# A change to a kernel

A Trainium2 kernel in Tile. Each change is traced through the code before it is run; then its result is given, and at the end why.

## The inputs

From the reference program:

~~~python
D_MODEL = 1024
BATCH = 1
SEQ = 256
DEPTH = 2
DEC_BATCH = 1
DEC_SEQ = 1024
PAST_LEN = 512
GRID_W = 64
HEAD_DIM = 64
RET_HEADS = 4
RET_DK = 64
RET_DV = 64
RET_W = RET_HEADS * RET_DV
RET_CHUNK = 128
GQA_HEADS = 6
GQA_KV_HEADS = 2
GQA_GROUP = GQA_HEADS // GQA_KV_HEADS
GQA_W = GQA_HEADS * HEAD_DIM
MLA_HEADS = 6
MLA_NOPE = 64
MLA_ROPE = 32
MLA_V = 64
MLA_Q_RANK = 256
MLA_KV_RANK = 128
MLA_W = MLA_HEADS * MLA_V
MIX_W = RET_W + GQA_W + MLA_W
Q_BLOCK = 128
ROPE_THETA = 10000.0
EPS = 1e-6
IN_SPLITS = (RET_W, RET_W, RET_W,
             GQA_HEADS * HEAD_DIM, GQA_KV_HEADS * HEAD_DIM, GQA_KV_HEADS * HEAD_DIM,
             MLA_Q_RANK, MLA_KV_RANK, MLA_ROPE,
             MIX_W)
IN_W = sum(IN_SPLITS)
kernel_name = 'hybrid_retention_gqa_mla_prefix_dit'
f32 = jnp.float32
~~~

The reference program's inputs, by name, type and shape:

~~~text
x_prompt: float32 [1, 256, 1024]
x_sample: float32 [1, 1024, 1024]
state_ret: float32 [1, 2, 2, 4, 64, 64]
cache_gqa_k: float32 [1, 2, 512, 2, 64]
cache_gqa_v: float32 [1, 2, 512, 2, 64]
cache_mla_ckv: float32 [1, 2, 512, 128]
cache_mla_kpe: float32 [1, 2, 512, 32]
c: float32 [1, 1024]
c_ctx: float32 [1024]
norm_g: float32 [2, 1024]
w_ada: float32 [2, 1024, 3072]
b_ada: float32 [2, 3072]
w_in: float32 [2, 1024, 2848]
ret_decay_logit: float32 [2, 2, 4]
gqa_q_norm: float32 [2, 64]
gqa_k_norm: float32 [2, 64]
mla_q_norm: float32 [2, 256]
mla_kv_norm: float32 [2, 128]
w_uq: float32 [2, 256, 576]
w_ukv: float32 [2, 128, 768]
w_out: float32 [2, 1024, 1024]
final_norm: float32 [1024]
~~~

## The kernel

This version passes the check below. Parts that the changes do not touch are left out, as marked.

~~~python
import functools
import math
from itertools import chain
from contextlib import nullcontext, ExitStack
import numpy as np
import concourse.bass as bass
from concourse import mybir
F32 = mybir.dt.float32
F32R = mybir.dt.float32r
I32 = mybir.dt.int32
AF = mybir.ActivationFunctionType
ALU = mybir.AluOpType
AX = mybir.AxisListType
PSUM = bass.MemoryType.PSUM
P = 128
D = 1024
NL = 8
NT = 10
KC = 8
DEPTH = 2
NCH = 14
# ... lines 22 to 24 left out
Y_H = 256
GMAX = 288
# ... lines 27 to 39 left out
WR = 3
# ... lines 41 to 58 left out
SB = 4
SD = 2
OH = 1
RB = 6
YV = 1
LEAD = 3
RN = 2
RF = 1
P3 = 1
ZP = [1, 1, 1, 1]
LG = 6
PG = 3
# ... lines 71 to 79 stand in the diff
    nc = tc.nc
    ctx = ExitStack()
    enter = ctx.enter_context
    V, A, G, T = nc.vector, nc.scalar, nc.gpsimd, nc.tensor
    dma = nc.sync.dma_start
    pin = tc.keep_in_program_order
    (y_prompt, y_sample, new_state, new_gk, new_gv, new_ckv, new_kpe) = O
    s_x = tc.dram_tile([NT * P, D], F32, name="s_x")
    s_gT = [tc.dram_tile([D, NT * P], F32, name=f"s_gT{l}") for l in range(DEPTH)]
    s_rkv = [tc.dram_tile([NT * P, 512], F32, name=f"s_rkv{l}") for l in range(DEPTH)]
    s_kv = [tc.dram_tile([NT * P, 256], F32, name=f"s_kv{l}") for l in range(DEPTH)]
    s_qrT = [tc.dram_tile([NT * 192, P], F32, name=f"s_qrT{l}") for l in range(DEPTH)]
    s_gkT = [tc.dram_tile([NCH * 128, P], F32, name=f"s_gkT{l}") for l in range(DEPTH)]
    s_mk = [tc.dram_tile([384, NCH * P], F32, name=f"s_mk{l}") for l in range(DEPTH)]
    s_mv = [tc.dram_tile([6 * P, NCH * 64], F32, name=f"s_mv{l}") for l in range(DEPTH)]
    s_kpT = [tc.dram_tile([NCH * 32, P], F32, name=f"s_kpT{l}") for l in range(DEPTH)]
    s_mt = [tc.dram_tile([P, 512], F32, name=f"s_mt{l}") for l in range(DEPTH)]
    s_gate = [tc.dram_tile([2, D], F32, name=f"s_gate{l}") for l in range(DEPTH)]
    cst = enter(tc.tile_pool(name="cst", reuse_waits="tile", bufs=1))
    wp = enter(tc.tile_pool(name="wp", reuse_waits="tile", bufs=4))
    wr = enter(tc.tile_pool(name="wr", reuse_waits="tile", bufs=1))
    sm = enter(tc.tile_pool(name="sm", reuse_waits="tile", bufs=4))
    pp = enter(tc.tile_pool(name="pp", reuse_waits="tile", bufs=1, space=PSUM))
    ident = cst.tile([P, P], F32, name="ident")
    dma(ident, I["ident"])
    yxs = cst.tile([P, NT, D], F32, name="yx")
    yx = [yxs[:, t, :] for t in range(NT)]
    def yh(t):
        return yx[t][:, Y_H:].rearrange("p (i s c) -> p s i c", s=2, c=64)
    modT = [cst.tile([P, 24, 2], F32, name=f"modT{l}") for l in range(DEPTH)]
    Avec = [cst.tile([P, 2, KC], F32, name=f"Avec{l}") for l in range(DEPTH)]
    scT = cst.tile([P, KC, 2], F32, name="scT")
    biasT = [cst.tile([P, 24], F32, name=f"biasT{l}") for l in range(DEPTH)]
    normT = [cst.tile([P, KC], F32, name=f"normT{l}") for l in range(DEPTH)]
    eps = cst.tile([P, 1], F32, name="eps")
    V.memset(eps, EPS)
    def bank(tag):
        if tag == "o":
            return pp.tile([P, 512], F32, name=tag, tag=tag, bufs=1)
        if tag == "m":
            tag = "tp"
        bufs = {"acc": NACC, "tp": 7 - NACC}[tag]
        return pp.tile([P, 512], F32, name=tag, tag=tag, bufs=bufs)
    def up(offset):
        return tc.high_priority(offset=offset) if offset else nullcontext()
    def newton(ss, n, c, bufs=4):
        x = sm.tile([P, 8], F32, name="nwx", tag="nwx")[:, :n]
        y = sm.tile([P, 8], F32, name="nwy", tag="nwy")[:, :n]
        u = sm.tile([P, 8], F32, name="nwu", tag="nwu")[:, :n]
        V.tensor_scalar(x, ss, c, EPS, op0=ALU.mult, op1=ALU.add)
        V.tensor_scalar(u.bitcast(I32), x.bitcast(I32), 1, None, op0=ALU.arith_shift_right)
        V.tensor_scalar(y.bitcast(I32), u.bitcast(I32), -1.0, float(0x5F3759DF), op0=ALU.mult, op1=ALU.add)
        V.tensor_scalar(x, x, -0.5, None, op0=ALU.mult)
        for _ in range(3):
            if n == 1:
                V.scalar_tensor_tensor(u, y, y, x, op0=ALU.mult, op1=ALU.mult)
            else:
                V.tensor_tensor(u, y, y, op=ALU.mult)
                V.tensor_tensor(u, u, x, op=ALU.mult)
            V.scalar_tensor_tensor(y, u, 1.5, y, op0=ALU.add, op1=ALU.mult)
        return y
# ... lines 141 to 146 left out
        A.activation(y, ss, AF.Ln, bias=eps, scale=c)
        A.activation(y, y, AF.Exp, scale=-0.5)
# ... lines 149 to 159 left out
        V.scalar_tensor_tensor(y, u, 1.5, y, op0=ALU.add, op1=ALU.mult)
# ... lines 161 to 164 left out
        G.tensor_scalar(wh, raw, 1.0, 1.0, op0=ALU.mult, op1=ALU.mult)
        G.tensor_tensor(wl, raw, wh.bitcast(F32), op=ALU.subtract)
    def split_early(raw, hi, lo):
        A.copy(hi, raw)
        V.tensor_tensor(lo, raw, hi.bitcast(F32), op=ALU.subtract)
    def split_mixed(raw, hi, lo):
        G.tensor_scalar(hi, raw, 1.0, 1.0, op0=ALU.mult, op1=ALU.mult)
        V.tensor_tensor(lo, raw, hi.bitcast(F32), op=ALU.subtract)
    SPLITS = [split_w, split_early, split_mixed]
    class Weights:
        def __init__(self, blocks):
            self.p1, self.todo, self.ready = None, [(i % 2, b, g) for i, b in enumerate(blocks) for g in range(4)], []
        def pump(self, count=1):
            for _ in range(count):
                if not self.todo:
                    return
                odd, (w, segs, by_head), g = self.todo.pop(0)
                pool = self.p1 if odd else wr
                n = sum(b - a for a, b in segs)
                raw = wp.tile([P, 2, GMAX], F32, name="raw", tag="raw", bufs=3)
                o = 0
                for a, b in segs:
                    if by_head and g:
                        for s, r0 in enumerate((Y_H, Y_H + 384)):
                            dma(raw[64 * s:64 * s + 64, :, o:o + b - a],
                                w[r0 + (g - 1) * 128:r0 + g * 128, a:b].rearrange("(k p) c -> p k c", p=64))
                    else:
                        dma(raw[:, :, o:o + b - a], w[g * 256:(g + 1) * 256, a:b].rearrange("(k p) c -> p k c", p=P))
# ... lines 193 to 195 left out
                if len(segs) == 2 and n == 256:
                    for k in range(2):
                        split_w(raw[:, k, :n].rearrange("p (s i c) -> p i s c", s=2, i=2),
                                *[x[:, k, :n].rearrange("p (i s c) -> p i s c", s=2, i=2) for x in (wh, wl)])
                else:
                    split_w(raw[:, :, :n], wh[:, :, :n], wl[:, :, :n])
                self.ready.append((wh, wl, n))
        def take(self):
# ... lines 204 to 206 left out
            return [(h, l) for h, l, _ in g], g[0][2]
    BLOCKS = [(b, min(4, NT - b)) for b in range(0, NT, 4)]
    def act_of(acts, t):
        return [a[:, :, t % 4 * 128:(t % 4 + 1) * 128] for a in acts[t // 4]]
    def project(act, gran, n):
        ps = bank("acc")[:, :n]
        ah, al = act
        for k in range(KC):
# ... lines 215 to 218 left out
            T.matmul(ps, al[:, k, :], wh, start=False, stop=(k == KC - 1))
        return ps
    def silu_cond():
        rows = wp.tile([P, 128], F32, name="crow", tag="msb", bufs=1)
        dma(rows[0:8, :], I["c"].rearrange("o (k p) -> (o k) p", p=P))
        dma(rows[8:16, :], I["c_ctx"].rearrange("(k p) -> k p", p=P))
        ps = bank("m")
        T.transpose(ps[:, :16], rows[0:16, :], ident[0:16, 0:16])
        th = sm.tile([P, 16], F32, name="th16", tag="th16", bufs=1)
        A.activation(th, ps[:, :16], AF.Tanh, scale=0.5)
        V.tensor_scalar(th, th, 0.5, 0.5, op0=ALU.mult, op1=ALU.add)
        V.tensor_tensor(scT.rearrange("p k s -> p s k"), ps[:, :16].rearrange("p (s k) -> p s k", s=2),
                        th.rearrange("p (s k) -> p s k", s=2), op=ALU.mult)
    def ada_rows():
        rows = wp.tile([P, 128], F32, name="brow", tag="msb", bufs=1)
        for l in range(DEPTH):
            dma(rows[32 * l:32 * l + 24, :], I["b_ada"][l].rearrange("(k p) -> k p", p=P))
            dma(rows[32 * l + 24:32 * l + 32, :], I["norm_g"][l].rearrange("(k p) -> k p", p=P))
        ps = bank("m")
        T.transpose(ps[:, :32 * DEPTH], rows[0:32 * DEPTH, :], ident[0:32 * DEPTH, 0:32 * DEPTH])
        for l in range(DEPTH):
            V.tensor_copy(biasT[l], ps[:, 32 * l:32 * l + 24])
            V.tensor_copy(normT[l], ps[:, 32 * l + 24:32 * l + 32])
    def ada(l, ns, pool, bufs, tag, wait=1, lag=1, done=None):
        w = I["w_ada"][l]
        late = []
        parts = [pool.tile([P, 256], F32, name=f"part{i}", tag=f"part{i}", bufs=1) for i in range(2)]
        def finish(n, part):
            pt = bank("m")[:, :256]
            for c in range(2):
                T.transpose(pt[:, c * 128:(c + 1) * 128], part[:, c * 128:(c + 1) * 128], ident)
            m = modT[l][:, 2 * n:2 * n + 2, :]
            V.tensor_reduce(m, pt.rearrange("p (c j q) -> p c q j", c=2, q=32)[:, :, 0:2, :], axis=AX.X, op=ALU.add)
            V.tensor_tensor(m, m, biasT[l][:, 2 * n:2 * n + 2].unsqueeze(2).to_broadcast([P, 2, 2]), op=ALU.add)
            if 4 <= n < 8:
                ks = slice(2 * n - 8, 2 * n - 6)
                V.scalar_tensor_tensor(Avec[l][:, :, ks], m.rearrange("p k s -> p s k"), 1.0,
                                       normT[l][:, ks].unsqueeze(1).to_broadcast([P, 2, 2]), op0=ALU.add, op1=ALU.mult)
                if done is not None:
                    done(2 * n - 8)
        cond = pool.tile([P, KC, 32], F32, name="cond", bufs=1)
        G.memset(cond, 0.0)
        G.tensor_scalar(cond[:, :, 0:2], scT, 1.0, None, op0=ALU.mult)
        todo = [(n, g) for n in ns for g in range(4)]
        raws = []
        def load():
            while todo and len(raws) < bufs - 1:
                n, g = todo.pop(0)
                raw = pool.tile([P, 2, 256], F32, name="raw", tag="raw", bufs=bufs)
                dma(raw, w[g * 256:(g + 1) * 256, n * 256:(n + 1) * 256].rearrange("(k p) c -> p k c", p=P))
                raws.append(raw)
        load()
        for _ in range(wait):
            yield
        for x, n in enumerate(ns):
            ps = bank(tag)[:, :256]
            for g in range(4):
                raw = raws.pop(0)
                for kk in range(2):
                    k = 2 * g + kk
                    j = k % 4
                    T.matmul(ps[32 * j:32 * j + 32, :], cond[:, k, :],
                             raw[:, kk, :], start=(k < 4), stop=(k >= 4), tile_position=(0, 32 * j))
                load()
                yield
                if g == lag and late:
                    finish(*late.pop())
            part = parts[x % 2]
            (A.copy if x % 2 else V.tensor_copy)(part, ps)
            late.append((n, part))
        yield
        yield
        finish(*late.pop())
        yield
    def ada_gate(l):
        gT = sm.tile([P, 2, 8], F32, name="gT", tag="gT", bufs=1)
        V.tensor_copy(gT, modT[l][:, 16:24, :].rearrange("p k s -> p s k"))
        ps = bank("m")
        T.transpose(ps[:16, :128], gT.rearrange("p s k -> p (s k)"), ident)
# ... lines 298 to 300 left out
    def sum_sq(x, junk):
        ss = sm.tile([P, 1], F32, name="ss1", tag="ss1")
        A.activation(junk, x, AF.Square, accum_out=ss)
        return ss
    def sum4(sq):
        ss = sm.tile([P, 1], F32, name="ss1", tag="ss1")
        V.tensor_reduce(ss, sq, axis=AX.X, op=ALU.add)
        return ss
    def rstd_x(t, junk):
        return rsq(sum_sq(yx[t], junk), 1, 1.0 / D)
    def scale_x(t, rstd):
        V.tensor_scalar(yx[t], yx[t], rstd, None, op0=ALU.mult)
    def norm_x(t, junk):
        scale_x(t, rstd_x(t, junk))
    def phase_a(l, t, v, act, copy=A.copy):
        for half in range(2):
# ... lines 317 to 319 left out
            split_x(v, act, 4 * half, 4 * half + 4, copy)
    def transposed_x(t, half):
        pt = bank("tp")
        for c in range(4):
            k = half * 4 + c
            T.transpose(pt[:, c * 128:(c + 1) * 128], yx[t][:, k * 128:(k + 1) * 128], ident)
        return pt
    def modulated(l, t, k, pt, v):
        s = 0 if t < NL else 1
        src, dst = pt[:, k % 4 * 128:(k % 4 + 1) * 128], v[:, k * 128:(k + 1) * 128]
        if k in (0, 2, 4, 5, 6):
            A.activation(dst, src, AF.Identity, scale=Avec[l][:, s, k:k + 1], bias=modT[l][:, k, s:s + 1])
        else:
            V.tensor_scalar(dst, src, Avec[l][:, s, k:k + 1], modT[l][:, k, s:s + 1], op0=ALU.mult, op1=ALU.add)
    def pool_copy(o, i):
        G.tensor_scalar(o, i, 1.0, 1.0, op0=ALU.mult, op1=ALU.mult)
    def split_x(v, act, k0, k1, copy=A.copy):
        ah, al = [a[:, k0:k1, :] for a in act]
        vv = v[:, k0 * 128:k1 * 128].rearrange("p (k c) -> p k c", c=128)
        copy(ah, vv)
        V.tensor_tensor(al, vv, ah.bitcast(F32), op=ALU.subtract)
    def rope(dst, src, cos, sin, h, dim, pa, eng=None):
        qd = dim // 4
# ... lines 343 to 345 left out
        V.tensor_tensor(t1, src, cos.unsqueeze(1).to_broadcast([P, h, dim]), op=ALU.mult)
# ... lines 347 to 352 left out
        (eng or G).tensor_tensor(dst, t1, t2, op=ALU.add)
    def rows(t):
        return slice(t * P, (t + 1) * P)
# ... lines 356 to 366 left out
    def phase_b(l, p1, acts, ws, first, first_side, first_done, att):
# ... lines 368 to 385 left out
        for _ in first_side:
            pass
        first_done()
        adr = pa_ctx.enter_context(tc.tile_pool(name=f"adr{l}", reuse_waits="tile", bufs=1, side="right"))
        side = chain(rest_of_ada(adr, 3) if l == 0 else (), decay_masks(l, adr, 3), cache_keys(l, adr, 3))
        pa = pa_ctx.enter_context(tc.tile_pool(name=f"pa{l}", reuse_waits="tile", bufs=1, side="right"))
# ... lines 392 to 423 left out
        sub = sub_ctx.enter_context(tc.tile_pool(name=f"uq{l}", reuse_waits="tile", bufs=1, side="right"))
        uqh = sub.tile([P, 2, 576], F32R, name="uqh")
        uql = sub.tile([P, 2, 576], F32R, name="uql")
        for j in range(2):
            raw = wp.tile([P, 2, GMAX], F32, name="raw", tag="raw", bufs=3)
            dma(raw, I["w_uq"][l][:, j * 288:(j + 1) * 288].rearrange("(k p) c -> p k c", p=P))
            split_w(raw, uqh[:, :, j * 288:(j + 1) * 288], uql[:, :, j * 288:(j + 1) * 288])
        def cq_fn(t, ps):
            cqn = pa.tile([P, 256], F32, name="e0", tag="qn", bufs=2)
            rstd = rsq(sum_sq(ps, cqn), 1, 1.0 / 256)
# ... lines 434 to 454 left out
        def cq_up(t, ch, cl):
            qo = p1.tile([P, 256], F32, name="qo", tag="eo", bufs=3)[:, :192]
            for j in range(2):
                pq = bank("tp" if j else "m")[:, :288]
# ... lines 459 to 482 left out
        def kv_fn(t, ps):
# ... lines 484 to 487 left out
            rstd = rsq(sum_sq(ps[:, 128:256], junk), 1, 1.0 / 128)
# ... lines 489 to 510 left out
        def headnorm(ps):
# ... lines 512 to 514 left out
            ss = sm.tile([P, 4], F32, name="ss4", tag="ss4")
            V.tensor_reduce(ss, qn.rearrange("p (h d) -> p h d", h=4), axis=AX.X, op=ALU.add)
            rstd = rsq(ss, 4, 1.0 / 64)
# ... lines 518 to 543 left out
        def gqb_fn(t, ps):
            q4 = headnorm(ps)
            if t >= 2:
                gqa_transposed(*kos.pop(0))
# ... lines 548 to 550 left out
            if t >= NL:
                dma(new_gk[0, l].rearrange("t h d -> t (h d)")[crow(t), :], o)
            kos.append((t, o))
        kos = []
        def gqa_transposed(t, o):
            for i0, i1 in ((0, 4), (4, 6)):
                pt = bank("tp")
                for i in range(i0, i1):
                    T.transpose(pt[:, (i - i0) * 128:(i - i0 + 1) * 128], yx[t][:, Y_H + i * 128:Y_H + (i + 1) * 128], ident)
                if i1 == 6:
                    T.transpose(pt[:, 384:512], o, ident)
                A.copy(yx[t][:, Y_H + i0 * 128:Y_H + i1 * 128], pt[:, :(i1 - i0) * 128])
# ... lines 563 to 565 left out
        def z_blk(c, post):
            gran, _ = ws.take()
            for j in range(2):
                for b, m in BLOCKS:
                    n = m * 128
                    ps = bank("acc")[:, :n]
                    ah, al = acts[b // 4]
                    for k in range(KC):
                        if k == KC // 2 and m == 4:
# ... lines 575 to 578 left out
                        T.matmul(ps, wh, al[:, k, :], start=False, stop=(k == KC - 1))
                    for h in range(0, n, 256):
                        th = p1.tile([P, 256], F32, name="th", tag="th", bufs=2)
                        A.activation(th, ps[:, h:h + 256], AF.Tanh, scale=0.5)
                        o = p1.tile([P, 256], F32, name="eo", tag="eo", bufs=3)
                        V.scalar_tensor_tensor(o, th, 1.0, ps[:, h:h + 256], op0=ALU.add, op1=ALU.mult)
# ... lines 585 to 587 left out
        for fn in (rk_fn, rq_fn, cq_fn, kv_fn):
            blk(fn, post=side, posts=0 if fn is cq_fn else 1)
        sub_ctx.close()
        tab_ctx = ExitStack()
        tab = tab_ctx.enter_context(tc.tile_pool(name=f"gt{l}", reuse_waits="tile", bufs=1, side="right"))
        gw_q = weighted_rope(g_q, "q")
        gw_k = weighted_rope(g_k, "k")
        blk(gqa_fn, post=side)
        blk(gqb_fn, post=side, posts=PO)
        for _ in side:
            pass
        tab_ctx.close()
        pa_ctx.close()
        def aside():
# ... lines 602 to 611 stand in the diff
                if i % n == n - 1:
                    yield
        def lifted(g):
            while True:
                with up(OR):
                    if next(g, 0) == 0:
                        return
                yield
        more = lifted(aside())
        for c in range(4):
            z_blk(c, more)
        for _ in more:
            pass
# ... lines 625 to 630 stand in the diff
        dma(tmp[:, 0:n].rearrange("p (l a b) -> p l a b", l=DEPTH, a=2),
            I["ret_decay_logit"].unsqueeze(0).to_broadcast([P, DEPTH, 2, 4]))
        dma(tmp[:, n:n + 4], I["dect"])
        return tmp
    def decays(tmp):
        n = DEPTH * 8
        x, dect = tmp[:, 0:n], tmp[:, n:n + 4]
        ab, e, u, u2, p = [tmp[:, 32 + n * i:32 + n * (i + 1)] for i in range(5)]
        V.tensor_scalar(ab, x, -1.0, None, op0=ALU.mult)
        V.tensor_tensor(ab, ab, x, op=ALU.max)
        A.activation(e, ab, AF.Exp, scale=-1.0)
        V.tensor_scalar(u, e, 2.0, None, op0=ALU.add)
        V.reciprocal(u, u)
        V.tensor_tensor(u, u, e, op=ALU.mult)
        V.tensor_tensor(u2, u, u, op=ALU.mult)
        V.tensor_scalar(p, u2, 1.0 / 17, None, op0=ALU.mult)
        for k in (15, 13, 11, 9, 7, 5, 3):
            V.scalar_tensor_tensor(p, p, 1.0 / k, u2, op0=ALU.add, op1=ALU.mult)
        V.scalar_tensor_tensor(p, p, 1.0, u, op0=ALU.add, op1=ALU.mult)
        V.tensor_scalar(u, x, 0.0, None, op0=ALU.min)
        V.scalar_tensor_tensor(lg_all.rearrange("p l a b -> p (l a b)"), p, -2.0, u, op0=ALU.mult, op1=ALU.add)
        for k in range(4):
# ... lines 653 to 773 stand in the diff
        kc, pc, st = tmp(), tmp(), tmp()
        dma(kc.rearrange("p (c h d) -> p c h d", c=4, h=2), I["cache_gqa_k"][0, l].rearrange("(c p) h d -> p c h d", p=P))
        dma(pc[:, 0:128].rearrange("p (c d) -> p c d", c=4), I["cache_mla_kpe"][0, l].rearrange("(c p) d -> p c d", p=P))
        for _ in range(4):
            yield
        pt = bank("tp")
        for i in range(4):
            T.transpose(pt[:, i * 128:(i + 1) * 128], kc[:, i * 128:(i + 1) * 128], ident)
        A.copy(st, pt)
        dma(s_gkT[l][0:512, :].rearrange("(i r) c -> r i c", r=P), st.rearrange("p (i c) -> p i c", i=4))
        pt = bank("tp")
        T.transpose(pt[:, 0:128], pc[:, 0:128], ident)
        A.copy(pc[:, 128:256], pt[:, 0:128])
# ... lines 787 to 801 stand in the diff
            split_w(raw[:, :, i, :], u[2 * i], u[2 * i + 1])
        ukh, ukl, uvh, uvl = [x.rearrange("p h d -> p (h d)") for x in u]
        yield
        def transposed(b, m, cn):
            n = m * 128
            pt = bank("tp")
            for i in range(m):
                T.transpose(pt[:, i * 128:(i + 1) * 128], cn[:, i, :], ident)
            ch = lt.tile([P, 512], F32R, name="ch", tag="ch", bufs=2)[:, :n]
            cl = lt.tile([P, 512], F32R, name="cl", tag="cl", bufs=2)[:, :n]
            A.copy(ch, pt[:, :n])
# ... lines 813 to 818 stand in the diff
            for j in range(3):
                js = slice(j * 128, (j + 1) * 128)
                pk = bank("tp")[:, :m * 128]
                T.matmul(pk, ukh[:, js], ch, start=True, stop=False)
                T.matmul(pk, ukl[:, js], ch, start=False, stop=False)
                T.matmul(pk, ukh[:, js], cl, start=False, stop=True)
                st = lt.tile([P, 512], F32, name="sk", tag="sk", bufs=2)[:, :m * 128]
                A.copy(st, pk)
                dma(s_mk[l][js, b * 128:(b + m) * 128], st)
                yield
            if x + 1 < len(cns):
                nxt = transposed(*cns[x + 1])
                yield
            sv = lt.tile([P, 6, 4, 64], F32, name="sv", tag="sv", bufs=1)
            for c in range(m):
                cs = slice(c * 128, (c + 1) * 128)
                pv = bank("tp")[:, :384]
# ... lines 836 to 838 left out
                V.tensor_copy(sv[:, :, c, :], pv.rearrange("p (h d) -> p h d", h=6))
                if c % 2:
                    yield
            dma(s_mv[l].rearrange("(h p) (c d) -> p h c d", p=P, d=64)[:, :, b:b + m, :], sv[:, :, :m, :])
    def decay_masks(l, pool, bufs):
        def tmp():
            return pool.tile([P, 2, 256], F32, name="raw", tag="raw", bufs=bufs).rearrange("p a b -> p (a b)")
        con, mt, ab = tmp(), tmp(), tmp()
        rel, msk = [con[:, 256 * i:256 * (i + 1)].rearrange("p (d c) -> p d c", d=2) for i in range(2)]
        dma(rel, I["rel"])
        dma(msk, I["msk"])
        for _ in range(4):
            yield
        for h in range(4):
# ... lines 853 to 855 left out
            A.activation(a, rel[:, 0, :], AF.Exp, scale=lg_all[:, l, 0, h:h + 1])
            A.activation(b, rel[:, 1, :], AF.Exp, scale=lg_all[:, l, 1, h:h + 1])
            V.tensor_tensor(m, a, msk[:, 0, :], op=ALU.mult)
            V.tensor_tensor(b, b, msk[:, 1, :], op=ALU.mult)
            V.tensor_tensor(m, m, b, op=ALU.add)
            yield
        V.tensor_scalar(mt, mt, 0.125, None, op0=ALU.mult)
        dma(s_mt[l], mt)
# ... lines 864 to 877 left out
    def attention(l, att):
        kvr = att.ctx.enter_context(tc.tile_pool(name=f"kvr{l}", reuse_waits="tile", bufs=1, side="right"))
# ... lines 880 to 903 left out
        def gv_rows(kvh, c, st):
            hs = slice(kvh * 64, (kvh + 1) * 64)
# ... lines 906 to 913 left out
            return lazy(lambda: (at if i % 2 else kvr).tile([P, NCH * P], F32R, name="K", tag="K" + kind, bufs=1))
        def new_v(pool, kind, bufs):
            return lazy(lambda: pool().tile([P, NCH, 128], F32R, name="V", tag="V" + kind, bufs=bufs))
# ... lines 917 to 933 left out
        def kr_items():
            kpr = kvr.tile([P, NCH * P], F32R, name="kpr")
            src = s_kpT[l].rearrange("(t r) c -> r t c", r=32)
            def load(ks, n, st):
                for j in range(4):
                    dma(st[32 * j:32 * j + 32, :n].rearrange("p (t c) -> p t c", c=P), src[:, ks.start // P:ks.stop // P, :])
# ... lines 940 to 946 left out
        def q_piece(p):
# ... lines 948 to 956 left out
            hs, os = slice(64 * mla, 64 * mla + 64), slice(64 - 64 * mla, 128 - 64 * mla)
# ... lines 958 to 1001 left out
                        st = pool.tile([P, 512], F32, name="st", tag="st", bufs=depth + 1)
# ... lines 1003 to 1071 left out
        def pv_job(p, b, c0, c1):
            if b == 0 and c0 == 0:
                p.po = bank("o")[:, :256]
            last = p.nb * p.nch - 1
# ... lines 1076 to 1082 left out
            if b == p.nb - 1 and c1 == p.nch:
                hs = slice(64 * p.mla, 64 * p.mla + 64)
# ... lines 1085 to 1112 left out
        def advance(jobs):
# ... lines 1114 to 1120 left out
            if trs and trs[0][0] <= s and (trs[0][2], trs[0][3]) in trs[0][1].pn:
                _, p, i, b = trs.pop(0)
# ... lines 1123 to 1154 left out
        for _ in range(PF):
            step()
            yield
        for n, p in enumerate(pairs):
# ... lines 1159 to 1161 left out
            for b in range(p.nb):
                for u in range(2):
                    trs.append((njobs + LAG_T, p, u, b))
                    njobs += 1
            for u in range(2):
                for b in range(p.nb):
                    if early[0] == 0:
                        yield "prepared"
                        at = att.ctx.enter_context(tc.tile_pool(name=f"at{l}", reuse_waits="tile", bufs=1))
                    early[0] -= 1
                    if at is None:
# ... lines 1173 to 1194 left out
    def x_src(l, t):
        if l:
            return s_x[rows(t), :]
        return I["x_sample"][0, rows(t), :] if t < NL else I["x_prompt"][0, crow(t), :]
    def phase_d(l, p1, acts, ws, after):
        with tc.tile_pool(name=f"pg{l}", reuse_waits="tile", bufs=1, side="right") as pg, tc.tile_pool(name=f"pd{l}", reuse_waits="tile", bufs=1, side="right") as pd:
            gate = pg.tile([P, 2, D], F32, name="gate")
            for s in range(2):
                dma(gate[:, s, :], s_gate[l][s:s + 1, :].to_broadcast([P, D]))
            def load_g(t):
                g = pg.tile([P, D], F32, name="gt", tag="gt", bufs=3)
                dma(g.rearrange("p (k c) -> p k c", c=128), s_gT[l].rearrange("(k p) t -> p k t", p=P)[:, :, rows(t)])
                return g
# ... lines 1208 to 1223 stand in the diff
                dma(fn, I["final_norm"].unsqueeze(0).to_broadcast([P, D]))
            sq = pd.tile([P, NT, 4], F32, name="sq")
            gated(0)
            for c in range(4):
                gran, n = ws.take()
                for t in range(NT):
                    if c == 0 and t + 1 < NT:
                        gated(t + 1)
                    if c == 1 and t == 0:
                        ln_exp_tables()
                    ps = project(act_of(acts, t), gran, n)
                    if t in (0, 2, 4, 6):
                        ws.pump()
                    s = 0 if t < NL else 1
                    e = pd.tile([P, 256], F32, name="eg", tag="eg", bufs=2)
                    V.tensor_tensor(e, ps, gate[:, s, c * 256:(c + 1) * 256], op=ALU.mult)
                    xc = yx[t][:, c * 256:(c + 1) * 256]
                    (V if c == 3 else G).tensor_tensor(xc, xc, e, op=ALU.add)
                    A.activation(e, xc, AF.Square, accum_out=sq[:, t, c:c + 1])
                    if fn is not None:
                        G.tensor_tensor(xc, xc, fn[:, c * 256:(c + 1) * 256], op=ALU.mult)
                    if c == 3:
                        after(t, sq[:, t, :], fn, pd)
    def open_p1(ws):
        st = ExitStack()
        p1 = st.enter_context(tc.tile_pool(name="p1", reuse_waits="tile", bufs=1))
        ws.p1 = p1
        acts = [[p1.tile([P, KC, m * 128], F32R, name=f"a{x}{b}") for x in "hl"] for b, m in BLOCKS]
        return st, p1, acts
    def gate_ada(pool, bufs):
        yield from ada(0, range(8, 12), pool, bufs, "o", WG)
        ada_gate(0)
    def rest_of_ada(pool, bufs):
        yield from ada(1, range(12), pool, bufs, "acc", WR)
        ada_gate(1)
    silu_cond()
    ws = Weights(in_blocks(0))
    st, p1, acts = open_p1(ws)
    ax_ctx = ExitStack()
    ax = ax_ctx.enter_context(tc.tile_pool(name="ax0", reuse_waits="tile", bufs=1, side="right"))
    ln_exp_tables()
    def axv():
        return ax.tile([P, D], F32, name="axv", tag="ax", bufs=2)
    loaded, normed, held = [], [], []
    def load_x():
        t = len(loaded)
        if t < NT:
            dma(yx[t], x_src(0, t))
            loaded.append(t)
    def norm_next():
        t = len(normed)
        if t < len(loaded):
            norm_x(t, axv())
            normed.append(t)
    def hold():
        held.append([transposed_x(0, half) for half in range(2)] + [axv()])
# ... lines 1280 to 1282 left out
    def modulate_first(k):
        if not held:
            early.append(k)
            return
        for kk in (k, k + 1):
            modulated(0, 0, kk, held[0][kk // 4], held[0][2])
        split_x(held[0][2], act_of(acts, 0), k, k + 2)
    events = {}
    for x in W0:
        events.setdefault(x, []).append(ws.pump)
    for x in X0:
        events.setdefault(x, []).append(load_x)
    for x in N0:
        events.setdefault(x, []).append(norm_next)
    lgt = []
    for x, f in zip(E0, (ada_rows, hold, lambda: lgt.append(decay_loads(ax)))):
        events.setdefault(x, []).append(f)
    for i, _ in enumerate(ada(0, [0, 4, 1, 5, 2, 6, 3, 7], ax, 11, "acc", done=modulate_first)):
        for f in events.get(i, ()):
            f()
    while len(loaded) < NT:
        load_x()
    att = Attention(0)
    def first_a(t):
# ... lines 1307 to 1310 left out
        if t:
            phase_a(0, t, axv(), act_of(acts, t), pool_copy if t >= PC else A.copy)
# ... lines 1313 to 1315 left out
    phase_b(0, p1, acts, ws, first_a,
            gate_ada(ax, 11), ax_ctx.close, att)
    st.close()
    for l in range(DEPTH):
        ws = Weights(out_blocks(l) + (in_blocks(l + 1) if l + 1 < DEPTH else []))
        att.run(ws)
        st, p1, acts = open_p1(ws)
        av_ctx = ExitStack()
        av = av_ctx.enter_context(tc.tile_pool(name=f"av{l}", reuse_waits="tile", bufs=1, side="right"))
        ss, rstd = {}, {}
# ... lines 1326 to 1369 left out
_OUTS = [(1, 256, 1024), (1, 1024, 1024), (1, 2, 2, 4, 64, 64), (1, 2, 256, 2, 64), (1, 2, 256, 2, 64),
         (1, 2, 256, 128), (1, 2, 256, 32)]
def _rope_tables(n_tok, dim, grid_w=64, theta=10000.0):
# ... lines 1373 to 1382 left out
def _constants():
# ... lines 1384 to 1388 left out
    rel = np.stack([np.maximum(d, 0), np.maximum(-d, 0)], 1).astype(f)
# ... lines 1390 to 1393 left out
def kernel(**inputs):
# ... lines 1395 to 1403 left out
    outs = [nc.dram_tensor(f"out_{i}_dram", s, F32, kind="ExternalOutput").ap() for i, s in enumerate(_OUTS)]
# ... lines 1405 to 1408 left out
~~~

## The check

Each version is built for the chip and then run in the instruction-level simulator with its race detector on. The run must end, and the outputs must be finite and agree with the reference within bounds. A version can fail by a data race, a semaphore race, a deadlock, NaN or inf, wrong values, a read of memory that it has not written, or a refusal by the build. The simulator fills memory that was never written with NaN and refuses most reads of bytes that still belong to an earlier tile. Tile gives a tile its slot at its first write; tiles of one tag take their slots in the order in which the code first writes them, while other ready work may be reordered; a deadlock over slots is found when the kernel is built. The race detector takes semaphore waits and drains, with what follows from them, as order. Queue order serves between TensorE's matmuls and transposes, except in the row-tile case below; on another engine it does not order a compute instruction's write after an earlier compute instruction's read, whatever the distance. It also counts as data races, when nothing orders them, two engines on one PSUM bank and 32-partition quadrant, reads included; two matmuls from different row tiles of one tiling mode into one bank and quadrant; and two Pool instructions in which different Q7 cores both read or both write the same 16 partitions, the cores being counted from each operand's start partition. A wait on an engine's compute instruction covers its earlier compute instructions. Most reads of SBUF or PSUM bytes last written under another tensor's name are refused, padding included.

## Change 1, to the kernel above

~~~diff
--- before.py
+++ after.py
@@ -71,9 +71,6 @@
 PF = 12
 SM = 1
 SV = 0
-RW = 1
-PINV = 0
-PINT = 0
 WG = 1
 PO = 1
 def hybrid_trunk(tc, I, O):
@@ -602,10 +599,13 @@
             while kos:
                 gqa_transposed(*kos.pop(0))
                 yield
-            with tc.tile_pool(name=f"lt{l}", reuse_waits="tile", bufs=1, side="right") as lt:
-                yield from grouped(latents(l, lt), LG)
-            with tc.tile_pool(name=f"rt{l}", reuse_waits="tile", bufs=1, side="right") as rt:
-                yield from retention(l, rt)
+            with tc.tile_pool(name=f"kv{l}", reuse_waits="tile", bufs=1, side="right") as kvp:
+                load = kv_loader(l, kvp)
+                kv = load(NT - 1)
+                with tc.tile_pool(name=f"lt{l}", reuse_waits="tile", bufs=1, side="right") as lt:
+                    yield from grouped(latents(l, lt), LG)
+                with tc.tile_pool(name=f"rt{l}", reuse_waits="tile", bufs=1, side="right") as rt:
+                    yield from retention(l, rt, load, kv)
             yield from grouped(att.prepare(), PG)
         def grouped(g, n):
             for i, _ in enumerate(g):
@@ -625,6 +625,7 @@
     lg_all = cst.tile([P, DEPTH, 2, 4], F32, name="lg")
     dec_all = cst.tile([P, DEPTH, 4, 4], F32, name="dec")
     cdec_all = cst.tile([P, DEPTH, 4], F32, name="cdec")
+    lgT_all = cst.tile([P, DEPTH, 4], F32, name="lgT")
     def decay_loads(pool):
         tmp = pool.tile([P, 128], F32, name="lgt")
         n = DEPTH * 8
@@ -653,121 +654,129 @@
             V.tensor_scalar(dec_all[:, :, k, :], lg_all[:, :, k % 2, :], dect[:, k:k + 1], None, op0=ALU.mult)
         A.activation(dec_all, dec_all, AF.Exp)
         V.tensor_scalar(dec_all[:, :, 2:4, :], dec_all[:, :, 2:4, :], 0.125, None, op0=ALU.mult)
-        A.activation(cdec_all[0:64], lg_all[0:64, :, 0, :], AF.Exp, scale=128.0)
-        A.activation(cdec_all[64:128], lg_all[64:128, :, 1, :], AF.Exp, scale=128.0)
-    def retention(l, rt):
-        if True:
-            lg, dec, cdec = lg_all[:, l], dec_all[:, l], cdec_all[:, l]
-            MT = rt.tile([P, 4, 128], F32, name="MT")
-            dma(MT.rearrange("p h c -> p (h c)"), s_mt[l])
-            def bc(ap, lo=0, hi=P):
-                return ap.unsqueeze(2).to_broadcast([hi - lo, 4, 64])
-            def h4(ap):
-                return ap.rearrange("p (h d) -> p h d", h=4)
-            S = rt.tile([P, NT, 256], F32, name="S")
-            dma(S[0:64, 0, :].rearrange("p (h e) -> p h e", h=4), I["state_ret"][0, l, 0].rearrange("h d e -> d h e"))
-            V.memset(S[0:64, NL, :], 0.0)
-            fin = rt.tile([P, 256], F32, name="fin")
-            def load(t):
-                kv = rt.tile([P, 512], F32, name="kv", tag="kv", bufs=3)
-                dma(kv, s_rkv[l][rows(t), :])
-                return kv
-            def increments(t, kv):
-                kd = rt.tile([P, 4, 2, 64], F32, name="kd", tag="kd", bufs=1)
+        for d in range(2):
+            V.tensor_copy(lgT_all[64 * d:64 * d + 64], lg_all[64 * d:64 * d + 64, :, d, :])
+        A.activation(cdec_all, lgT_all, AF.Exp, scale=128.0)
+    def kv_loader(l, pool):
+        def load(t):
+            kv = pool.tile([P, 512], F32, name="kv", tag="kv", bufs=3)
+            dma(kv, s_rkv[l][rows(t), :])
+            return kv
+        return load
+    def retention(l, rt, load, kv):
+        dec, cdec = dec_all[:, l], cdec_all[:, l]
+        MT = rt.tile([P, 4, 128], F32, name="MT")
+        dma(MT.rearrange("p h c -> p (h c)"), s_mt[l])
+        pos = rt.tile([P, 128], F32, name="pos")
+        dma(pos[0:64, :], I["rel"][0:1, 0, :].to_broadcast([64, 128]))
+        dma(pos[64:128, :], I["rel"][127:128, 1, :].to_broadcast([64, 128]))
+        def bc(ap, lo=0, hi=P):
+            return ap.unsqueeze(2).to_broadcast([hi - lo, 4, 64])
+        def h4(ap):
+            return ap.rearrange("p (h d) -> p h d", h=4)
+        F, B = slice(0, 64), slice(64, 128)
+        S = rt.tile([P, NT, 256], F32, name="S")
+        fin = rt.tile([P, 256], F32, name="fin")
+        for d, t in ((F, 0), (B, NL - 1)):
+            dma(h4(S[d, t, :]), I["state_ret"][0, l, d.start // 64].rearrange("h d e -> d h e"))
+        V.memset(S[F, NL, :], 0.0)
+        V.memset(S[B, NT - 1, :], 0.0)
+        decT = rt.tile([P, 4, 128], F32, name="decT")
+        for h in range(4):
+            lg = lgT_all[:, l, h:h + 1]
+            A.activation(decT[:, h, :], pos, AF.Exp, scale=lg, bias=lg)
+        def advanced(eng, d, nxt, cur, inc):
+            if inc is not nxt:
+                eng.tensor_tensor(h4(nxt), h4(cur), bc(cdec[d], d.start, d.stop), op=ALU.mult)
+                eng.tensor_tensor(nxt, nxt, inc, op=ALU.add)
+            else:
+                st = rt.tile([P, 256], F32, name="cur", tag="cur", bufs=2)[d]
+                eng.tensor_tensor(h4(st), h4(cur), bc(cdec[d], d.start, d.stop), op=ALU.mult)
+                eng.tensor_tensor(nxt, nxt, st, op=ALU.add)
+        def increments(t, kv):
+            kd = rt.tile([P, 4, 2, 64], F32, name="kd", tag="kd", bufs=2)
+            V.tensor_tensor(kd, h4(kv[:, 0:256]).unsqueeze(2).to_broadcast([P, 4, 2, 64]),
+                            dec[:, 2:4, :].rearrange("p a h -> p h a").unsqueeze(3).to_broadcast([P, 4, 2, 64]), op=ALU.mult)
+            ps = bank("m")
+            for h in range(4):
+                T.matmul(ps[:, h * 64:(h + 1) * 64], kd[:, h, :, :].rearrange("p a b -> p (a b)"),
+                         kv[:, 256 + h * 64:256 + (h + 1) * 64], start=True, stop=True)
+            if t not in (0, NL, NT - 1):
+                advanced(V, B, S[B, t - 1, :], S[B, t, :], ps[B, :256])
+            elif t == NL:
+                advanced(V, B, fin[B, :], S[B, t, :], ps[B, :256])
+            elif t == NT - 1:
+                V.tensor_copy(S[B, t - 1, :], ps[B, :256])
+            if t != NL - 1:
+                A.copy(S[F, t + 1, :] if t != NT - 1 else fin[F, :], ps[F, :256])
+        for t in range(NT - 1, -1, -1):
+            yield
+            nx_kv = load(t - 1) if t else load(0)
+            increments(t, kv)
+            kv = nx_kv
+        BD = rt.tile([P, 2, 256], F32, name="BD")
+        V.memset(BD, 0.0)
+        def stage_a(t, kv):
+            q = yx[t][:, 0:256]
+            pt = bank("tp")
+            for h in range(4):
+                T.transpose(pt[:, h * 128:(h + 1) * 128], q[:, h * 64:(h + 1) * 64].unsqueeze(1).to_broadcast([P, 2, 64]), ident)
+            pk = bank("tp")
+            for j in range(2):
+                T.transpose(pk[:, j * 128:(j + 1) * 128], kv[:, j * 128:(j + 1) * 128], ident)
+            qdT = rt.tile([P, 4, 128], F32, name="qdT", tag="qdT", bufs=2)
+            V.tensor_tensor(qdT.rearrange("p h c -> p (h c)"), pt, decT.rearrange("p h c -> p (h c)"), op=ALU.mult)
+            pq = pt.rearrange("p (j x c) -> p x j c", j=2, x=2)
+            A.copy(BD[0:64, :, 0:128], pq[0:64, 0])
+            A.copy(BD[64:128, :, 128:256], pq[64:128, 1])
+            kT = rt.tile([P, 2, 128], F32, name="kT", tag="kT", bufs=1)
+            A.copy(kT.rearrange("p j c -> p (j c)"), pk[:, 0:256])
+            if t < NL - 1:
+                advanced(G, F, S[F, t + 1, :], S[F, t, :], S[F, t + 1, :])
+            elif t == NL:
+                advanced(G, F, fin[F, :], S[F, NT - 1, :], fin[F, :])
                 for d in range(2):
-                    i = V.tensor_tensor(kd[:, :, d, :], h4(kv[:, 0:256]), bc(dec[:, 2 + d, :]), op=ALU.mult)
-                    if PINV and d == 0:
-                        pin(i)
-                ps = bank("m")
-                for h in range(4):
-                    i = T.matmul(ps[:, h * 64:(h + 1) * 64], kd[:, h, :, :].rearrange("p a b -> p (a b)"),
-                             kv[:, 256 + h * 64:256 + (h + 1) * 64], start=True, stop=True)
-                    if PINT and h == 0:
-                        pin(i)
-                if t != NL - 1:
-                    nxt = S[0:64, t + 1, :] if t != NT - 1 else fin[0:64, :]
-                    V.tensor_tensor(h4(nxt), h4(S[0:64, t, :]), bc(cdec[0:64, :], 0, 64), op=ALU.mult)
-                    V.tensor_tensor(nxt, nxt, ps[0:64, :256], op=ALU.add)
-                A.copy(S[64:128, t, :], ps[64:128, :256])
-            kv = load(0)
-            for _ in range(RW):
-                yield
-            for t in range(NT):
-                yield
+                    dma(new_state[0, l, d].rearrange("h d e -> d h e"), h4(fin[64 * d:64 * d + 64, :]))
+            return kv, qdT, kT
+        def stage_b(kT):
+            pa = bank("m")
+            for j in range(2):
+                T.matmul(pa[:, j * 256:(j + 1) * 256], kT[:, j, :], BD[:, j, :], start=True, stop=True)
+            At = rt.tile([P, 4, 128], F32, name="At", tag="At", bufs=1)
+            V.tensor_tensor(At.rearrange("p h c -> p (h c)"), pa, MT.rearrange("p h c -> p (h c)"), op=ALU.mult)
+            return At
+        def stage_c(t, kv, qdT, At):
+            po = bank("o")[:, :256]
+            for h in range(4):
+                hs = slice(h * 64, (h + 1) * 64)
+                T.matmul(po[:, hs], At[:, h, :], kv[:, 256 + h * 64:256 + (h + 1) * 64], start=True, stop=False)
+                T.matmul(po[:, hs], qdT[:, h, :], S[:, t, hs], start=False, stop=True)
+            sq = rt.tile([P, 256], F32, name="osq", tag="osq")
+            A.activation(sq, po, AF.Square)
+            ss = sm.tile([P, 4], F32, name="ss4", tag="ss4")
+            V.tensor_reduce(ss, h4(sq), axis=AX.X, op=ALU.add)
+            rstd = newton(ss, 4, 1.0 / 64)
+            o = rt.tile([P, 256], F32, name="oret", tag="cur", bufs=2)
+            V.tensor_tensor(h4(o), h4(po), bc(rstd), op=ALU.mult)
+            return o
+        def stage_d(t, o):
+            pt = bank("tp")[:, :256]
+            for i in range(2):
+                T.transpose(pt[:, i * 128:(i + 1) * 128], o[:, i * 128:(i + 1) * 128], ident)
+            A.copy(yx[t][:, 0:256], pt)
+        st, At, outs = {}, {}, {}
+        for t in range(NT + 3):
+            yield
+            if t >= 3:
+                stage_d(t - 3, outs.pop(t - 3))
+            if 2 <= t < NT + 2:
+                outs[t - 2] = stage_c(t - 2, st[t - 2][0], st[t - 2][1], At.pop(t - 2))
+            if 1 <= t <= NT:
+                At[t - 1] = stage_b(st[t - 1][2])
+            if t < NT:
                 nx_kv = load(t + 1) if t + 1 < NT else None
-                increments(t, kv)
+                st[t] = stage_a(t, kv)
                 kv = nx_kv
-            for seq in (range(NL - 1, -1, -1), range(NT - 1, NL - 1, -1)):
-                cur = rt.tile([P, 256], F32, name="cur", tag="cur", bufs=2)
-                if seq[-1] == 0:
-                    dma(cur[64:128, :].rearrange("p (h e) -> p h e", h=4), I["state_ret"][0, l, 1].rearrange("h d e -> d h e"))
-                else:
-                    V.memset(cur[64:128, :], 0.0)
-                for t in seq:
-                    last = t == seq[-1]
-                    nx = None
-                    if not (last and t == 0):
-                        nx = fin if last else rt.tile([P, 256], F32, name="cur", tag="cur", bufs=2)
-                        V.tensor_tensor(h4(nx[64:128, :]), h4(cur[64:128, :]), bc(cdec[64:128, :], 0, 64), op=ALU.mult)
-                        V.tensor_tensor(nx[64:128, :], nx[64:128, :], S[64:128, t, :], op=ALU.add)
-                    V.tensor_copy(S[64:128, t, :], cur[64:128, :])
-                    cur = nx
-                yield
-            for d in range(2):
-                dma(new_state[0, l, d].rearrange("h d e -> d h e"), fin[64 * d:64 * d + 64, :].rearrange("p (h e) -> p h e", h=4))
-            BD = rt.tile([P, 2, 256], F32, name="BD")
-            V.memset(BD, 0.0)
-            def stage_a(t, kv):
-                q = yx[t][:, 0:256]
-                qd = rt.tile([P, 4, 2, 64], F32, name="qd", tag="kd", bufs=1)
-                for d in range(2):
-                    V.tensor_tensor(qd[:, :, d, :], h4(q), bc(dec[:, d, :]), op=ALU.mult)
-                pt = bank("tp")
-                for h in range(4):
-                    T.transpose(pt[:, h * 128:(h + 1) * 128], qd[:, h, :, :].rearrange("p a b -> p (a b)"), ident)
-                qdT = rt.tile([P, 4, 128], F32, name="qdT", tag="qdT", bufs=2)
-                A.copy(qdT.rearrange("p h c -> p (h c)"), pt)
-                pt = bank("tp")
-                for j in range(2):
-                    T.transpose(pt[:, j * 128:(j + 1) * 128], q[:, j * 128:(j + 1) * 128], ident)
-                    T.transpose(pt[:, 256 + j * 128:256 + (j + 1) * 128], kv[:, j * 128:(j + 1) * 128], ident)
-                pq = pt[:, 0:256].rearrange("p (j c) -> p j c", j=2)
-                A.copy(BD[0:64, :, 0:128], pq[0:64])
-                A.copy(BD[64:128, :, 128:256], pq[64:128])
-                kT = rt.tile([P, 2, 128], F32, name="kT", tag="kT", bufs=1)
-                V.tensor_copy(kT.rearrange("p j c -> p (j c)"), pt[:, 256:512])
-                return kv, qdT, kT
-            def stage_b(kT):
-                pa = bank("m")
-                for j in range(2):
-                    T.matmul(pa[:, j * 256:(j + 1) * 256], kT[:, j, :], BD[:, j, :], start=True, stop=True)
-                At = rt.tile([P, 4, 128], F32, name="At", tag="At", bufs=1)
-                V.tensor_tensor(At.rearrange("p h c -> p (h c)"), pa, MT.rearrange("p h c -> p (h c)"), op=ALU.mult)
-                return At
-            def stage_c(t, kv, qdT, At):
-                po = bank("o")[:, :256]
-                for h in range(4):
-                    hs = slice(h * 64, (h + 1) * 64)
-                    T.matmul(po[:, hs], At[:, h, :], kv[:, 256 + h * 64:256 + (h + 1) * 64], start=True, stop=False)
-                    T.matmul(po[:, hs], qdT[:, h, :], S[:, t, hs], start=False, stop=True)
-                sq = rt.tile([P, 256], F32, name="osq", tag="osq")
-                A.activation(sq, po, AF.Square)
-                ss = sm.tile([P, 4], F32, name="ss4", tag="ss4")
-                V.tensor_reduce(ss, h4(sq), axis=AX.X, op=ALU.add)
-                rstd = newton(ss, 4, 1.0 / 64)
-                V.tensor_tensor(h4(yx[t][:, 0:256]), h4(po), bc(rstd), op=ALU.mult)
-            st, At = {}, {}
-            kv = load(0)
-            for t in range(NT + 2):
-                yield
-                if t >= 2:
-                    stage_c(t - 2, st[t - 2][0], st[t - 2][1], At.pop(t - 2))
-                if 1 <= t <= NT:
-                    At[t - 1] = stage_b(st[t - 1][2])
-                if t < NT:
-                    nx_kv = load(t + 1) if t + 1 < NT else None
-                    st[t] = stage_a(t, kv)
-                    kv = nx_kv
     def cache_keys(l, pool, bufs):
         def tmp():
             return pool.tile([P, 2, 256], F32, name="raw", tag="raw", bufs=bufs).rearrange("p a b -> p (a b)")
@@ -787,15 +796,15 @@
         dma(s_kpT[l][0:128, :], pc[:, 128:256])
         yield
     def latents(l, lt):
-        raw = lt.tile([P, 6, 2, 64], F32, name="ukv")
-        dma(raw.rearrange("p h a d -> p (h a d)"), I["w_ukv"][l])
-        cns = []
-        for b in range(0, NCH, 4):
+        raw = lt.tile([P, 6, 2, 2, 64], F32, name="ukv", tag="sv", bufs=1)[:, :, 0]
+        dma(raw, I["w_ukv"][l].rearrange("p (h a d) -> p h a d", h=6, a=2))
+        def load(b):
             m = min(4, NCH - b)
-            cn = lt.tile([P, 4, 128], F32, name="cn", tag="cn", bufs=4)
+            cn = lt.tile([P, 4, 128], F32, name="cn", tag="cn", bufs=3)
             src = I["cache_mla_ckv"][0, l] if b == 0 else s_kv[l][(b - 4) * P:(b - 4 + m) * P, 128:256]
             dma(cn[:, :m, :], src.rearrange("(c p) d -> p c d", p=P))
-            cns.append((b, m, cn))
+            return b, m, cn
+        cns = [load(b) for b in range(0, NCH - 4, 4)]
         u = [lt.tile([P, 6, 64], F32R, name=f"u{i}") for i in range(4)]
         yield
         for i in range(2):
@@ -813,6 +822,7 @@
             V.tensor_tensor(cl, pt[:, :n], ch.bitcast(F32), op=ALU.subtract)
             return b, m, ch, cl
         nxt = transposed(*cns[0])
+        cns.append(load(12))
         for x in range(len(cns)):
             b, m, ch, cl = nxt
             yield
@@ -1208,16 +1218,13 @@
             gts = {t: load_g(t) for t in range(2)}
             def gated(t):
                 gt = gts.pop(t)
-                pt = bank("tp")[:, :Y_H]
-                for i in range(2):
-                    T.transpose(pt[:, i * 128:(i + 1) * 128], yx[t][:, i * 128:(i + 1) * 128], ident)
-                V.scalar_tensor_tensor(gt[:, Y_H:], yx[t][:, Y_H:], 0.5, gt[:, Y_H:], op0=ALU.mult, op1=ALU.mult)
-                V.scalar_tensor_tensor(gt[:, :Y_H], pt, 0.5, gt[:, :Y_H], op0=ALU.mult, op1=ALU.mult)
+                for k in range(0, KC, 4):
+                    c = slice(k * 128, (k + 4) * 128)
+                    V.scalar_tensor_tensor(gt[:, c], yx[t][:, c], 0.5, gt[:, c], op0=ALU.mult, op1=ALU.mult)
+                    split_x(gt, act_of(acts, t), k, k + 4)
                 dma(yx[t], x_src(l, t))
                 if t + 2 < NT:
                     gts[t + 2] = load_g(t + 2)
-                for k in range(0, KC, 4):
-                    split_x(gt, act_of(acts, t), k, k + 4)
             fn = None
             if l == DEPTH - 1:
                 fn = pd.tile([P, D], F32, name="fn")
~~~

### Trace

1. The diff in order.
   - RW, PINV and PINT go.
   - `aside` opens pool `kv{l}` around `lt` and `rt`, and loads kv of chunk 9 early.
   - `lgT_all` [128,2,4] joins `cst`.
   - `decays` fills it and takes `cdec_all` from it in one activation.
   - `retention` is rewritten: `pos`, `decT`, `advanced`, a descending increments loop, stages a to d, and tag `cur` shared by `cur` and `oret`.
   - `latents` puts `ukv` under tag `sv`, and `cn` falls from 4 bufs to 3.
   - `gated` drops its transposes and splits earlier.

2. Decays. `V.tensor_copy(lgT_all[64 * d:64 * d + 64], lg_all[64 * d:64 * d + 64, :, d, :])` fills partitions 0-63 from d=0 and 64-127 from d=1, all [64,2,4]. The activation reads all 128 partitions after both copies. The result equals the two removed half activations, so this closes.

3. Slots of tag `kv`, bufs=3. The first loop holds kv(t) and loads kv(t-1); its last trip, t=0, executes `load(0)` again, and that tile enters the second loop. In the second loop, trip t=5 runs stage_c(3), the last reader of kv(3), before `load(6)`, so live tiles are 4, 5 and 6. Trip 9 loads nothing. Three slots suffice.

4. Latents. `raw` is `[P, 6, 2, 2, 64][:, :, 0]`, giving [128,6,2,64] of 6144 bytes stride, the same size as `sv` [128,6,4,64]. The DMA writes exactly the viewed half, and `split_w(raw[:, :, i, :], ...)` reads only that. `sv` is first written after both splits in code order, so its slot can free. `cns` starts with b = 0, 4, 8 (`range(0, 10, 4)`); `load(12)` comes after `transposed(*cns[0])`, which is the last reader of cn 0. `len(cns)` is then 4 when the range is made. m = 2 for b=12, with `:m` on write and read. No slot cycle arises.

5. Space. During latents: +6144 for kv, -3072 for `ukv`, -2048 for the fourth `cn`, so +1024 bytes. In `rt`, `pos` adds 512, `decT` 2048 and the second `kd` 2048, while `kv` has moved out to its own pool. The total cannot be formed from the printed lines.

6. Increments, t from 9 down to 0.
   - t=9: `V.tensor_copy(S[B, 8, :], ps[B, :256])`, right because S[B,9] is zero; `A.copy(fin[F, :], ps[F, :256])`.
   - t=8: fin[B] = cdec·S[B,8] + ps; S[F,9] = ps.
   - t=7: S[B,6] from S[B,7], which the state DMA wrote; no forward copy, since S[F,8] is the memset zero.
   - t=4: S[B,3] = cdec·S[B,4] + ps; S[F,5] = ps.
   - t=0: only S[F,1] = ps.
   All of S[B,0..9] and S[F,0..9] is written before use. A and V read one PSUM bank in different quadrants, and Tile inserts the semaphores. VectorE takes one PSUM tensor per instruction here, which the Trainium skill's PSUM page allows.

7. Does S[F,t] hold the increment or the state after that loop? For t = 1..7 and 9 it holds a raw increment, as fin[F] does. The state must be formed in stage_a: S[F,t+1] should become cdec·S[F,t] + (old S[F,t+1]).

8. The line that does this is `advanced(G, F, S[F, t + 1, :], S[F, t, :], S[F, t + 1, :])`, and `advanced` selects by `if inc is not nxt:`. Which branch runs? The two arguments are separate subscript expressions. Each indexing of a tile returns an access pattern describing a view; two evaluations yield two Python objects, even if they describe the same bytes. `is` compares identity, so `inc is not nxt` is true, and the branch meant for a PSUM increment runs.

9. Following that branch at t=0: the first GpSimd op writes `nxt` = S[F,1] = cdec·S[F,0], destroying the increment of chunk 0. The second writes S[F,1] = nxt + inc, both the same bytes: 2·cdec·S[F,0]. At t=3, S[F,4] = 2·cdec·S[F,3], and no token's k or v enters. At t=6, S[F,7] is still only a multiple of the initial state. At t=8, `advanced(G, F, fin[F, :], S[F, NT - 1, :], fin[F, :])` again has two indexings: fin[F] = 2·cdec·S[F,9], and chunk 9's increment is gone. `dma(new_state...)` then sends that to an output. The values are finite, provided the doubled factors stay moderate (at most 2^7 over seven steps).

10. Would an order problem appear sooner? The two GpSimd ops touch partitions 0-63 with every operand starting at 0, so each core meets its own 16 partitions; Tile also tracks the dependencies. stage_c(t) reads S[:, t] one trip after stage_a(t) and two after the writer stage_a(t-1). No unordered pair shows.

11. Stage a. The transposes take `q[:, h*64:(h+1)*64].unsqueeze(1).to_broadcast([P, 2, 64])`, a repeated read of 128 elements; rows 0-63 and 64-127 both hold head h. Dim 0 steps partitions and the later dims stay within a row, as the Trainium skill's SBUF page demands. `qdT` = pt·decT, with decT = exp(lg·pos + lg): row 0 of `rel` gives position c if d counts forward, so c+1; row 127 gives 127-c, so 128-c. The definition of `d` is left out. `pq[0:64, 0]` holds heads 0 and 2, `pq[64:128, 1]` heads 1 and 3, matching the pairs in kT.

12. Tag `cur`, two slots. In trip 5 stage_d(2) reads oret(2), then oret(3) and cur(5) are first written. By then oret(2) is already read by the transposes, so its slot can free. In trip 8, after trip 7, oret(6) and any `cur` follow releases already issued; trips 9 to 11 write oret(7), oret(8) and oret(9). Since step 8 sends calls to the first branch, `cur` is never allocated, and oret alone alternates. No deadlock.

13. stage_d transposes o into columns 0-255 of yx[t], features on partitions. `gated` then multiplies those columns directly by the gate in [feature, token] form and splits all eight k slices before `dma(yx[t], ...)`. The layout agrees with the removed transposes, so this closes.

14. Weighing. Pool slots, PSUM use, layouts and first writes all close. The identity test in `advanced` sends every forward step to the wrong branch on every schedule: lost increments and doubled states reach `new_state` and, through stage_c, `y_sample`. Forecast: the run ends with finite numbers that miss the reference.

Verdict before the run: it gives wrong values (chance of passing: 10 in 100).

### Result

The version was refused by the build.

~~~text
AssertionError: matmul: the stationary operand (lhsT) lowers to [[10240, 128], [0, 2], [1, 64]], which must be a [K, M] pattern with exactly one free dimension (got 3 dims including the partition dim); slice or rearrange lhsT so its free dims merge (the compiler back end: "RHS AP can only have one free dimension")
  line 617, in lifted: if next(g, 0) == 0:
  line 608, in aside: yield from retention(l, rt, load, kv)
  line 778, in retention: st[t] = stage_a(t, kv)
  line 723, in stage_a: T.transpose(pt[:, h * 128:(h + 1) * 128], q[:, h * 64:(h + 1) * 64].unsqueeze(1).to_broadcast([P, 2, 64]), ident)
~~~

## Trying a fix

The message says that `lhsT` of the transpose at line 723 lowers to `[[10240, 128], [0, 2], [1, 64]]`. Here 10240 is the row of `yxs` (NT * D), 2 is the broadcast count and 64 the head width. A step of 0 cannot merge with a step of 1, so two free dimensions remain. The added `q[...].unsqueeze(1).to_broadcast([P, 2, 64])` sets this off; the removed code transposed a written copy. A repair must supply 128 adjacent elements per head. Tag `kd` already holds that shape, so a copy there costs no slot and needs no column tiles. Behind it lies the fault of step 8: both forward calls of `advanced` index `nxt` and `inc` separately, so `inc is not nxt` overwrites the increment. One bound view must serve as both.

~~~diff
--- before.py
+++ after.py
@@ -719,7 +719,9 @@
         def stage_a(t, kv):
             q = yx[t][:, 0:256]
+            qd = rt.tile([P, 4, 2, 64], F32, name="qd", tag="kd", bufs=2)
+            V.tensor_copy(qd, h4(q).unsqueeze(2).to_broadcast([P, 4, 2, 64]))
             pt = bank("tp")
             for h in range(4):
-                T.transpose(pt[:, h * 128:(h + 1) * 128], q[:, h * 64:(h + 1) * 64].unsqueeze(1).to_broadcast([P, 2, 64]), ident)
+                T.transpose(pt[:, h * 128:(h + 1) * 128], qd[:, h, :, :].rearrange("p a b -> p (a b)"), ident)
             pk = bank("tp")
             for j in range(2):
@@ -733,7 +735,9 @@
             A.copy(kT.rearrange("p j c -> p (j c)"), pk[:, 0:256])
             if t < NL - 1:
-                advanced(G, F, S[F, t + 1, :], S[F, t, :], S[F, t + 1, :])
+                nxt = S[F, t + 1, :]
+                advanced(G, F, nxt, S[F, t, :], nxt)
             elif t == NL:
-                advanced(G, F, fin[F, :], S[F, NT - 1, :], fin[F, :])
+                nxt = fin[F, :]
+                advanced(G, F, nxt, S[F, NT - 1, :], nxt)
                 for d in range(2):
                     dma(new_state[0, l, d].rearrange("h d e -> d h e"), h4(fin[64 * d:64 * d + 64, :]))
~~~

Each transpose now reads 128 adjacent elements, the form the removed code used, and `kd` keeps its two slots. The forward state becomes cdec times the state plus the stored increment. New is that `cur` tiles really alternate with `oret` in two slots; each `cur` is spent within its trip and `stage_d` reads the older `oret` first, so no cycle appears. The space total and the left-out definition of `rel` remain unproven, but most likely hold. Chance of passing: 80 in 100.

The patched version was refused by the build.

~~~text
ValueError: Not enough space for pool "rt0" with 31.5 kb per partition, max_allocated=0 in MemoryType.SB. There was 30.375 kb per partition left
  Pool allocated at kernel.py:607
  line 1417, in kernel: hybrid_trunk(tc, ins, outs)
  line 1377, in hybrid_trunk: ctx.close()
~~~

### A second try, on top of the first

The first fault is gone: the build now reaches pool allocation, where a fault it hid shows, which step 5 left open. The message wants 31.5 kb for `rt0` where 30.375 kb is left. The printed tiles sum to that: `S` 10240 bytes, `kd` and `qdT` 4096 each, `MT`, `decT`, `BD`, `At` and `cur` 2048 each, `fin`, `kT` and `osq` 1024 each, `pos` 512, in all 32256. The added `decT`, `pos` and second `kd` set it off, with 6144 for `kv` held outside. The copy `qd` uses `kd` and adds nothing. A repair must free 1152 bytes. `At` has the size of `kd` and can take its second slot, idle between trips of the second loop. Cutting `kd` to one slot would also fit, but would undo the double buffer.

~~~diff
--- before.py
+++ after.py
@@ -747,5 +747,5 @@
             for j in range(2):
                 T.matmul(pa[:, j * 256:(j + 1) * 256], kT[:, j, :], BD[:, j, :], start=True, stop=True)
-            At = rt.tile([P, 4, 128], F32, name="At", tag="At", bufs=1)
+            At = rt.tile([P, 4, 128], F32, name="At", tag="kd", bufs=2)
             V.tensor_tensor(At.rearrange("p h c -> p (h c)"), pa, MT.rearrange("p h c -> p (h c)"), op=ALU.mult)
             return At
~~~

The pool falls by 2048 bytes to 30208, which is 29.5 kb against 30.375 kb. In trip t `stage_c` reads `At` of t-2 first, then `At` of t-1 and `qd` of t are written; `qd` of t-1 was spent in the trip before, so two slots serve without a cycle. `lt` sums to 30 kb and fits the same gap. The numbers of the rewritten retention and a race are now tested for the first time, as are the totals of later pools. Chance of passing: 80 in 100.

The patched version passed the check.

The run confirms that all operands lower, that every pool finds its space and that the numbers agree, though the patched version was not run on a chip. The patch cures the faults of both refusals. It keeps two slots of `kd` but ties `At` to them and adds a VectorE copy in each `stage_a`. The first try said that a repair must supply 128 adjacent elements per head. The message asks only for one free dimension, and adjacent elements are one way to have it. The bound-view hunks were not run alone, so the need for them is not proven.

## Why change 1 failed

The rule that decides the first refusal is the message's own: a stationary operand may have one free dimension. The data is that operand because a transpose is a matmul, `out = in.T @ identity` on the TensorE page of the Trainium skill. Before the change `qd` was a written tile that held both scaled forms of q for each head, and its last two dims merged.

A second rule decides the next refusal: all the tiles of a pool, each tag counted with its slots, must fit in what the open pools leave. Before the change one slot of `kd` and the absence of `pos` and `decT` kept the sum within it.

On a chip. The build refuses this version, so no program exists and nothing reaches a chip.

The trace in hindsight. Step 11 went wrong. It called the operand "a repeated read of 128 elements" and closed it with "Dim 0 steps partitions and the later dims stay within a row". That partition rule was taken as sufficient; how many free dimensions a stationary operand may have was not asked. The printed code gave a hint: `increments` passes `kd[:, h, :, :].rearrange("p a b -> p (a b)")`, and the removed `qd` transpose merged its dims in the same way.

Step 5 stopped too soon. The tiles of `rt` are all printed and can be summed; only the space left for the pool depends on other lines. Step 14 then let "Pool slots" close and never came back to space.

Step 14's forecast, a run that ends with wrong numbers, was false, since the build refused the version. The identity fault that it rests on, from steps 7 to 9, was never run, because the first refusal came before it and the first try already passed one bound view. It follows only if each indexing returns a new object, and the code that decides this is not printed. The patched version passes one bound view as both arguments, so the `cur` branch runs in either case.

Step 4's "6144 bytes stride" holds only as the tile's row per partition: the view covers half of those bytes, and heads lie 1024 bytes apart. Step 10 miscounts the trips: trip t runs `stage_c(t - 2, ...)` and `stage_a(t, kv)`, so stage_c(t) comes two trips after stage_a(t) and three after the writer stage_a(t-1). The order it argues for still holds.

To carry over. When a change gives a transpose or matmul a new view as its stationary operand, a broadcast one above all, write out the [step, count] list and check that its free dims merge into one; a repeat with step 0 and a count above 1 beside a unit-step run does not. When it adds tiles or slots to a pool, or moves some into a pool held open around it, sum the whole pool together with the pools open beside it.
